# A change to a kernel

A Trainium2 kernel in raw Bass. Each change is traced through the code before it is run; then its result is given, and at the end why.

## The inputs

From the reference program:

~~~python
D_MODEL = 2048
BATCH = 1
SEQ = 256
DEPTH = 1
HEAD_DIM = 128
N_ATTN_HEADS = 8
ATTN_WIDTH = N_ATTN_HEADS * HEAD_DIM
CONV_CHANNELS = D_MODEL - ATTN_WIDTH
CONV_GROUPS = 8
MIX_WIDTH = ATTN_WIDTH + CONV_CHANNELS
IN_COLS = 3 * ATTN_WIDTH + 2 * CONV_CHANNELS
MOBA_BLOCK = 256
MOBA_TOPK = 3
Q_CHUNK = 64
CONV_WIDTH = 31
D_FF = 4 * D_MODEL
RMS_EPS = 1e-6
LN_EPS = 1e-5
DEPTH_2 = 2
GRID_W = 64
CTX_LEN = 256
HALF_DIM = HEAD_DIM // 2
AXIS_FREQS = HEAD_DIM // 4
ROPE_THETA = 10000.0
N_HEADS_A = 8
N_KV_A = 2
N_HEADS_B = 8
N_KV_B = 2
G_A = N_HEADS_A // N_KV_A
G_B = N_HEADS_B // N_KV_B
Q_BLOCK = 128
WINDOW = 128
BAND = Q_BLOCK + 2 * WINDOW
ATTN_SCALE = HEAD_DIM ** -0.5
NEG_INF = -1e30
Q_W = (N_HEADS_A + N_HEADS_B) * HEAD_DIM
KV_A_W = N_KV_A * HEAD_DIM
KV_B_W = N_KV_B * HEAD_DIM
KV_W = 2 * KV_A_W + 2 * KV_B_W
ATTN_WIDTH_2 = Q_W
EVEN_IN = Q_W + KV_W + ATTN_WIDTH_2
POOL_WIDTH = D_MODEL
POOL_SIZES = (2, 4, 8, 16)
N_POOL_GROUPS = len(POOL_SIZES)
EPS = 1e-6
def setup_inputs(seed=0):
    out = dict(first_inputs(seed))
    for name, value in second_inputs(seed + 1).items():
        if name != "x":
            out[name + "_2"] = value
    return out
def setup_inputs(seed=0):
    import zlib
    import numpy as np
    out = dict(_drawn_inputs(seed))
    spreads = {}
    factors = {'g_mix_pre': 2.945,
     'b_glu': 3.598,
     'ln_conv_g': 3.406,
     'ln_conv_b': 4.214,
     'g_mix_post': 3.649,
     'g_ffn_pre': 4.186,
     'g_ffn_post': 4.714,
     'ev_mod_b_2': 3.235,
     'ev_pre_g_2': 5.105,
     'ev_post_g_2': 22.478,
     'ev_q_norm_2': 8.0,
     'ev_k_norm_2': 8.0,
     'ev_sink_2': 8.0,
     'od_mod_b_2': 4.494,
     'od_pre_g_2': 4.745,
     'od_post_g_2': 23.053,
     'od_pool_scale_2': 3.255}
    for name, (base, spread) in spreads.items():
        noise = np.random.default_rng([zlib.crc32(name.encode()), seed]).standard_normal(out[name].shape)
        drawn = base * np.exp(spread * noise) if base else spread * noise
        out[name] = __import__('jax').numpy.asarray(drawn.astype(out[name].dtype))
    for name, factor in factors.items():
        out[name] = (out[name] * factor).astype(out[name].dtype)
    return out
~~~

## The kernel

This version passes the check below. Parts that the changes do not touch are left out, as marked.

~~~python
import math
from contextlib import ExitStack
import numpy as np
import concourse.bass as bass
import concourse.mybir as mybir
F32 = mybir.dt.float32
F32R = mybir.dt.float32r
ACT = mybir.ActivationFunctionType
ALU = mybir.AluOpType
AX = mybir.AxisListType
P = 128
T = 256
TT = T // P
D = 2048
KT = D // P
BW = 512
NBLK = D // BW
STEPS = 8
KPS = KT // STEPS
SLOTS = 4
FT = BW // P
HEADS = 8
HD = 128
CONV_TILES = 8
TAPS = 31
# ... lines 26 to 28 left out
LN_EPS = 1e-5
POOL_PAD = 16
POOL_SIZES = (2, 4, 8, 16)
WINDOW = 128
GRID_W = 64
# ... lines 34 to 37 left out
            ("odu", 4, 4), ("odg", 4, 4), ("pool", 1, 4), ("odo", 4, 4)]
BLOCK, ACC = {}, {}
_b = _a = 0
for _name, _nb, _na in PRODUCTS:
# ... lines 42 to 47 stand in the diff
_n = _l = 0
for _name, _v in MOD_UNITS:
    MOD_STEP0[_name] = _n
    MOD_LOAD0[_name] = _l
# ... lines 52 to 66 left out
HPAD = T + PAD
UPAD = T + 2 * POOL_PAD
def build_program(nc, io, out):
# ... lines 70 to 73 left out
    tok = lambda ap: ap.rearrange("(t p) n -> p t n", p=P)
    with ExitStack() as ctx:
        def sb(name, shape, dt=F32):
            return ctx.enter_context(nc.sbuf_tensor(name, shape, dt))
        def sem(name):
            return ctx.enter_context(nc.semaphore(name))
        raw = sb("raw", [P, 4, 4, BW])
        w_hi = sb("w_hi", [P, SLOTS, KPS, BW], F32R)
        w_lo = sb("w_lo", [P, SLOTS, KPS, BW], F32R)
# ... lines 83 to 86 left out
        b_hi = sb("b_hi", [P, KT, T], F32R)
        b_lo = sb("b_lo", [P, KT, T], F32R)
# ... lines 89 to 91 left out
        ones = sb("ones", [P, P])
# ... lines 93 to 100 left out
        ssq_part = sb("ssq_part", [P, TT, NBLK])
# ... lines 102 to 104 left out
        ln_rstd = sb("ln_rstd", [P, T])
        EV_GATE, EV_SHIFT, EV_SHIFT_C, EV_SCALE, EV_SCALE_C, OD_SHIFT, OD_SCALE, OD_GATE = range(8)
        acc = [ctx.enter_context(nc.psum_tensor(f"acc{i}", [P, 1024], F32)) for i in range(2)]
        aux = ctx.enter_context(nc.psum_tensor("aux", [P, 4, 512], F32))
        h_dram = nc.dram_tensor("h_spill", (T, D), F32, kind="Internal").ap()
        def view(off, *shape):
            n = math.prod(shape)
            v = scratch[:, off:off + n]
            if len(shape) == 2:
                v = v.rearrange("p (a b) -> p a b", a=shape[0])
            elif len(shape) == 3:
                v = v.rearrange("p (a b c) -> p a b c", a=shape[0], b=shape[1])
            return v
        Y = view(R0, TT, D)
        X = view(R1, TT, D)
        grow = view(R2, D)
        junk = view(R3, 512).bitcast(mybir.dt.bfloat16).rearrange("p (t n) -> p t n", t=TT)
        qk_T = view(R0, 2 * HEADS, T)
        conv_in = view(R1, CONV_TILES, HPAD)
        v_tok1 = view(R1 + CONV_TILES * HPAD, TT, HEADS * HD)
        o = R1 + CONV_TILES * HPAD + TT * HEADS * HD
        sig = view(o, FT, T)
        prob1 = view(o, 2, TT, T)
# ... lines 128 to 135 stand in the diff
        ff_sum = Y
        relu = view(R2, FT, T)
        hid = view(R2 + FT * T, FT, T)
        q_T = view(R0, 16, T)
# ... lines 140 to 165 left out
        raw_in = [sem(f"raw_in{q}") for q in range(4)]
        hi_ready = sem("hi_ready")
        split_done = sem("split_done")
        step_done = sem("step_done")
        acc_free = sem("acc_free")
# ... lines 171 to 177 left out
        x_in = sem("x_in")
        grow_in = sem("grow_in")
# ... lines 180 to 194 left out
        conv_sq_ready = sem("conv_sq_ready")
        ln_sum = sem("ln_sum")
        ln_act = sem("ln_act")
        conv_hi = sem("conv_hi")
        conv_ready = sem("conv_ready")
        heads_hi = sem("heads_hi")
        heads_ready = sem("heads_ready")
        q_staged = sem("q_staged")
        v_staged = sem("v_staged")
        scores = sem("scores")
# ... lines 205 to 207 left out
        exp_done = sem("exp_done")
# ... lines 209 to 213 left out
        pv_done = sem("pv_done")
        head_copied = sem("head_copied")
        head_out = sem("head_out")
        y_squared = sem("y_squared")
# ... lines 218 to 240 left out
        def span(i, n):
            return slice(i, i + n) if isinstance(i, int) else bass.ds(i, n)
# ... lines 243 to 248 left out
        def _(sp):
            def load_block(b, w, row_tile, column):
                for q in range(4):
                    sp.wait_ge(split_done, 8 * b + 2 * q + 2)
                    sp.dma_start(raw[:, q], w[:, row_tile(4 * q), column]).then_inc(raw_in[q], 16)
            def rows(first=0):
                return lambda k: slice(first + k, first + k + 4)
            for tt in range(TT):
                sp.dma_start(X[:, tt, :], io["x"][tt * P:(tt + 1) * P, :]).then_inc(x_first[tt], 16)
            sp.dma_start(ident[:], io["ident"]).then_inc(const_in, 16)
            sp.dma_start(cols[:], io["cols"]).then_inc(const_in, 16)
            sp.dma_start(quad[:], io["quad"]).then_inc(const_in, 16)
            sp.dma_start(qk_gain[:, 0, :], io["q_norm"].partition_broadcast(P)).then_inc(const_in, 16)
            sp.dma_start(qk_gain[:, 1, :], io["k_norm"].partition_broadcast(P)).then_inc(const_in, 16)
            sp.dma_start(table[:, 0:512], io["dist_neg"]).then_inc(table_in, 16)
            W = weights["w_in"]
            with sp.Fori(0, 2) as i:
                for par, c0 in ((0, 4096), (1, 3072)):
                    load_block(BLOCK["u"] + 2 * i + par, W, rows(), bass.ds(c0 + BW * i, BW))
            with sp.Fori(0, 2) as half:
# ... lines 269 to 282 stand in the diff
                    load_block(b, weights["w_ff1"], rows(), span(D * g + BW * i, BW))
                else:
                    load_block(b, weights["w_ff2"], lambda k: span(KT * g + k, 4), span(BW * i, BW))
            with sp.Fori(0, FF_GROUPS - 1) as g:
# ... lines 287 to 294 left out
            sp.dma_start(grow, io["g_ffn_post"].partition_broadcast(P)).then_inc(grow_in, 16)
            sp.dma_start(table[:], io["ev_table"]).then_inc(table_in, 16)
            with sp.Fori(1, 4) as i:
                ff_block(g, 1, i)
            W = weights["ev_w_in"]
            load_block(BLOCK["evq"], W, rows(), slice(0, BW))
            sp.wait_ge(h_ready, 8)
            sp.dma_start(tok(h_dram), X).then_inc(h_out, 16)
            sp.wait_ge(ssq_ready, 10)
            sp.dma_start(Y, tok(io["ctx"])).then_inc(x_in, 16)
# ... lines 305 to 310 left out
            W = weights["ev_w_out"]
# ... lines 312 to 318 left out
            W = weights["od_w_in"]
# ... lines 320 to 324 left out
            for n in range(2 * TT):
                tt, half = n // 2, slice(D // 2 * (n % 2), D // 2 * (n % 2 + 1))
                sp.wait_ge(h_ready, 13 + n)
                sp.dma_start(out[tt * P:(tt + 1) * P, half], X[:, tt, half]).then_inc(out_done, 16)
            sp.wait_ge(out_done, 16 * 2 * TT)
        @block.gpsimd
        def _(pool):
            nc.gpsimd.memset(ones[:], 1.0).then_inc(ones_ready, 1)
# ... lines 333 to 337 left out
            def first_loads(unit, layer, part, turned=None):
                for half in range(2):
                    before = MOD_STEP0[unit] + (half - 1) * (MOD_VECTORS[unit] if half else 1)
                    if before > 0:
                        pool.wait_ge(mod_acc, before)
# ... lines 343 to 346 left out
            def load_mod(unit, layer, part, first, last):
                if last == first + 1:
                    for half in range(2):
                        load_half(unit, layer, part, first, half)
                else:
                    with pool.Fori(first, last) as kt:
# ... lines 353 to 375 stand in the diff
            load_mod("ev_shift", "ev", 0, 1, KT)
            first_loads("ev_scale", "ev", 1)
            load_mod("ev_scale", "ev", 1, 1, KT)
            first_loads("od_scale", "od", 1, "ev_scale")
            load_mod("od_scale", "od", 1, 1, KT // 2 + 1)
            def stage_q(h, par):
                if not isinstance(h, int) or h >= 2:
                    pool.wait_ge(scores, HEAD2 + h - 1)
                nc.gpsimd.tensor_copy(q_stage2[:, par, :], q_T[:, span(h, 1), :].rearrange("p a t -> p (a t)")).then_inc(q_staged, 1)
            def head_slots(i, slots, loads=True):
                for j in slots:
                    stage_q(4 * i + j + 1, (j + 1) % 2)
                    if j == 0:
                        pool.wait_ge(pv_done, HEAD2 + 4 * i + 2)
                        nc.gpsimd.tensor_copy(v_stage2, v_tok2[:, :, span(i * HD, HD)]).then_inc(v_staged, 1)
# ... lines 391 to 402 left out
        def _(act):
            def split_hi(b, steps):
                for s in steps:
                    act.wait_ge(step_done, 8 * b + s + 1)
                    if s % 2 == 0:
                        act.wait_ge(raw_in[s // 2], 16 * (b + 1))
                    nc.scalar.activation(w_hi[:, s % SLOTS], raw[:, s // 2, KPS * (s % 2):KPS * (s % 2) + KPS, :],
                                         ACT.Copy).then_inc(hi_ready, 1)
            def run_ahead(b):
                split_hi(b, range(4, 8))
                split_hi(b + 1, range(4))
            def most_ahead(b):
                split_hi(b, range(4, 8))
                split_hi(b + 1, range(2))
# ... lines 417 to 445 left out
            def row_block(name, i, par):
                block_done(BLOCK[name] + i)
                act.wait_ge(acc_free, 2 + ACC[name] + i)
                for tt in range(TT):
                    nc.scalar.activation(junk[:, tt, :], acc[par][:, BW * tt:BW * (tt + 1)], ACT.Square,
                                         accum_out=ssq_part[:, tt, span(i, 1)]).then_inc(y_squared, 1)
            def residual_squares(post):
                for n in range(2 * TT):
                    tt, half = n // 2, slice(D // 2 * (n % 2), D // 2 * (n % 2 + 1))
                    act.wait_ge(h_ready, 4 * {1: 0, 3: 1, 6: 2}[post] + n + 1)
                    nc.scalar.activation(Y[:, tt, half], X[:, tt, half], ACT.Square,
                                         accum_out=ssq_part[:, tt, n % 2:n % 2 + 1]).then_inc(ssq_ready, 1)
# ... lines 458 to 477 left out
            def qkv_read(n):
                half, part = n // 3, n % 3
                block_done(QKV + n)
                a2 = acc[n % 2][:, :]
                if part < 2:
                    e = nc.scalar.activation(qk_T[:, HEADS * part + FT * half:HEADS * part + FT * (half + 1), :],
                                             a2.rearrange("p (f t) -> p f t", f=FT), ACT.Copy)
                else:
                    e = nc.scalar.activation(v_tok1[:, :, BW * half:BW * (half + 1)], a2.rearrange("p (t n) -> p t n", t=TT), ACT.Copy)
                e.then_inc(acc_free, 1)
# ... lines 488 to 496 stand in the diff
                if m >= 1:
# ... lines 498 to 504 stand in the diff
                        e = nc.scalar.activation(prob1[:, p, tt, :], score1[p][:, T * tt:T * (tt + 1)], ACT.Exp,
                                                 bias=soft[:, p, 2 + tt:3 + tt], scale=SCALE, accum_out=soft[:, p, 4 + tt:5 + tt])
                    e.then_inc(exp_done, 1)
                    act.wait_ge(inv_ready, m + 1)
# ... lines 509 to 516 stand in the diff
                        act.wait_ge(heads_ready, m - 2)
                    nc.scalar.activation(head_o[:, 1 - p, :], aux[:, 3, 0:T], ACT.Copy).then_inc(head_copied, 1)
# ... lines 519 to 538 stand in the diff
                                         scale=col("ln_g", k)).then_inc(conv_sq_ready, 1)
# ... lines 540 to 556 stand in the diff
            root(2)
            norm_scaled(1, col("g_ffn_pre", 0, KT), a_hi)
            def ff_hidden(g):
                with act.Fori(0, 2) as i:
                    for par in range(2):
# ... lines 562 to 568 left out
                        nc.scalar.activation(b_hi[:, bass.ds(4 * bi, FT), :], hid, ACT.Copy).then_inc(hid_hi, 1)
            def ff_squares(g, bi):
                act.wait_ge(acc_free, 2 + ACC["ff"] + 8 * g + 4 + bi + 1)
                act.wait_ge(ff_squared, 4 * g + bi + 1)
                for tt in range(TT):
                    e = nc.scalar.activation(junk[:, tt, :], ff_sum[:, tt, span(BW * bi, BW)], ACT.Square,
                                             accum_out=ssq_part[:, tt, span(bi, 1)])
# ... lines 576 to 664 left out
            def head_slots(i, windowed, first=False):
                for j in range(4):
# ... lines 667 to 676 left out
                    for tt in range(TT):
                        e = nc.scalar.activation(prob2[:, p, tt, :], score2[p][:, 512 * tt:512 * (tt + 1)], ACT.Exp,
                                                 bias=soft[:, p, 2 + tt:3 + tt], scale=SCALE,
                                                 accum_out=soft[:, p, 4 + tt:5 + tt])
# ... lines 681 to 760 left out
        def _(dve):
            chain = [0]
            def link(ins):
                chain[0] += 1
                ins.then_inc(dve_self, 1)
                dve.wait_ge(dve_self, chain[0])
            def split_lo(b, steps):
                for s in steps:
                    dve.wait_ge(hi_ready, 8 * b + s + 1)
                    nc.vector.tensor_tensor(w_lo[:, s % SLOTS], raw[:, s // 2, KPS * (s % 2):KPS * (s % 2) + KPS, :],
                                            w_hi[:, s % SLOTS].bitcast(F32), ALU.subtract).then_inc(split_done, 1)
            def run_ahead(b, between=None):
                for m in range(4):
                    split_lo(b + (m >= 2), (4, 5) if m == 0 else (6, 7) if m == 1 else (0, 1) if m == 2 else (2, 3))
                    if between:
                        between(m)
            def most_ahead(b, between=None):
                for m in range(3):
                    split_lo(b + (m >= 2), (4, 5) if m == 0 else (6, 7) if m == 1 else (0, 1))
                    if between:
                        between(m)
# ... lines 782 to 795 left out
            def halves(unit, h0, n):
                for h in range(h0, h0 + n):
                    mod_step(unit, h // 2, h % 2)
            def three(unit, kt0):
                return lambda m: halves(unit, 2 * kt0 + (0, 2, 3, 5)[m], (2, 1, 2, 1)[m])
            def each(unit, h0, counts):
                return lambda m: halves(unit, h0 + sum(counts[:m]), counts[m])
# ... lines 803 to 855 left out
            tap_now = [0]
            def conv_taps(n):
                for o in range(tap_now[0], min(tap_now[0] + n, CONV_TILES * TAPS)):
                    pair, t, c = o // (2 * TAPS), o % (2 * TAPS) // 2, o % 2
                    ct = 2 * pair + c
                    src, y, w = conv_in[:, ct, t:t + T], conv_y[:, ct, :], col("w_dw", TAPS * ct + t)
                    if t == 0:
                        e = nc.vector.tensor_scalar(y, src, w, col("b_dw", ct), ALU.mult, ALU.add)
                    else:
                        dve.wait_ge(conv_tap, o - 1)
                        e = nc.vector.scalar_tensor_tensor(y, src, w, y, ALU.mult, ALU.add)
                    e.then_inc(conv_tap, 1)
                tap_now[0] += n
# ... lines 869 to 875 stand in the diff
                    e = nc.vector.scalar_tensor_tensor(conv_in[:, FT * i + f, PAD:HPAD], acc[1][:, T * f:T * (f + 1)],
                                                       col("b_glu", FT * i + f), sig[:, f, :], ALU.add, ALU.mult)
                e.then_inc(acc_free, 1)
                dve.wait_ge(acc_free, 2 + ACC["u"] + 2 * i + 2)
            QKV = BLOCK["qkv"]
# ... lines 881 to 888 stand in the diff
                s3 = score1[p].rearrange("p (t k) -> p t k", t=TT)
                if m < HEADS:
                    dve.wait_ge(scores, m + 1)
                    nc.vector.scalar_tensor_tensor(s3, dist_neg, col("slope", m), s3, ALU.mult, ALU.add).then_inc(biased, 1)
                    dve.wait_ge(biased, m + 1)
                    nc.vector.tensor_reduce(soft[:, p, 0:2], s3, AX.X, ALU.max).then_inc(head_max, 1)
# ... lines 895 to 959 stand in the diff
                        nc.vector.scalar_tensor_tensor(X[:, tt, half], Y[:, tt, half], norm_s[:, 6 + tt:7 + tt], X[:, tt, half],
                                                       ALU.mult, ALU.add).then_inc(h_ready, 1)
            def post_norm(n, meanwhile=None):
# ... lines 963 to 965 left out
            def residual_norm(n, squares, next_block):
                dve.wait_ge(ssq_ready, squares)
# ... lines 968 to 971 left out
            dve.wait_ge(x_in, 16)
            dve.wait_ge(acc_free, 2 + ACC["ff"])
            post_norm(1)
            residual_norm(2, 6, BLOCK["ff"])
# ... lines 976 to 985 stand in the diff
                        elif m and 3 * (n - 8) + m <= 2 * KT:
                            halves("ev_shift", 3 * (n - 8) + m - 1, 1)
                        elif n == 18 and m == 3:
# ... lines 989 to 1109 left out
            def head_slots(i, windowed, first=False):
                for j in range(4):
# ... lines 1112 to 1134 left out
                    for tt in range(TT):
                        nc.vector.tensor_scalar(prob2[:, p, tt, :], prob2[:, p, tt, :], soft[:, p, tt:tt + 1], None,
                                                ALU.mult).then_inc(prob_ready, 1)
# ... lines 1138 to 1150 left out
            def evo_mods(n):
                if n == 0:
                    return lambda m: mod_turn("od_scale", 0, 0, 3, raw_temp) if m == 2 else None
                return each("od_gate", 4 * (n - 1), (1, 1, 0) if n == 3 else (1, 1, 1, 1))
            for n in range(4):
# ... lines 1156 to 1162 stand in the diff
            mod_out(3, [(OD_SCALE, col("od_mod_b", KT, KT))])
            link(nc.vector.scalar_tensor_tensor(mod_cols[:, OD_SCALE, :], mod_cols[:, OD_SCALE, :], 1.0, col("od_pre_g", 0, KT),
                                                ALU.add, ALU.mult))
            residual_norm(7, 16, BLOCK["odu"])
# ... lines 1167 to 1170 left out
            def pool_windows(g):
                size = POOL_SIZES[g]
                bufs = (win_a, win_b)
                def add(level):
                    w, out_of = 2 ** (level + 1), 8 - 2 ** level
                    lo, hi = POOL_PAD - out_of, POOL_PAD + T + out_of
# ... lines 1177 to 1210 left out
            dve.wait_ge(acc_free, 2 + ACC["pool"])
            for g in range(4):
                split_lo(b + (g >= 2), range(4 + 2 * g, 6 + 2 * g) if g < 2 else range(2 * g - 4, 2 * g - 2))
                dve.wait_ge(step_done, 4 + 8 * b + 2 * (g + 1))
# ... lines 1215 to 1227 left out
            for n in range(4):
                b = BLOCK["odo"] + n
                split_lo(b, range(4, 8))
                if b < LAST_BLOCK:
# ... lines 1232 to 1238 stand in the diff
        def _(pe):
            def step_feature(b, s, a2, hi, lo, first=None):
                first = s == 0 if first is None else first
                for t in range(KPS):
                    k = KPS * s + t
                    for f in range(FT):
                        o = a2[:, T * f:T * (f + 1)]
                        wh = w_hi[:, s % SLOTS, t, P * f:P * (f + 1)]
                        wl = w_lo[:, s % SLOTS, t, P * f:P * (f + 1)]
                        nc.tensor.matmul(o, wh, hi[:, k, :], start=first and t == 0 and f % 2 == 0, stop=False, skip_group_check=True)
# ... lines 1249 to 1263 stand in the diff
                pe.wait_ge(acc_free, a + 1)
                for s in range(STEPS):
                    if ready is not None:
                        pe.wait_ge(ready, base + (KPS * s + KPS - 1) // per + 1)
                    pe.wait_ge(split_done, 8 * b + s + 9)
                    form(b, s, acc[par][:, :], hi, lo).then_inc(step_done, 1)
# ... lines 1270 to 1294 left out
            pe.sem_inc(step_done, SLOTS)
            pe.sem_inc(pv_done, 2)
# ... lines 1297 to 1302 left out
            def qkv_step(n, s):
                b = BLOCK["qkv"] + n
                if s == 0:
                    pe.wait_ge(acc_free, ACC["qkv"] + n + 1)
                pe.wait_ge(split_done, 8 * b + s + 9)
                form = step_feature if n % 3 < 2 else step_tokens
                form(b, s, acc[n % 2][:, :], a_hi, a_lo).then_inc(step_done, 1)
# ... lines 1310 to 1323 stand in the diff
                    pe.wait_ge(prob_ready, TT * m)
                    if m >= 2:
                        pe.wait_ge(prob_T_ready, m - 1)
                    for k in range(TT):
                        for tt in range(TT):
# ... lines 1329 to 1367 stand in the diff
                with pe.Fori(g0, g0 + groups) as g:
                    with pe.Fori(0, 2) as i:
                        for par in range(2):
                            bi = 8 * g + 2 * i + par
# ... lines 1372 to 1397 left out
            for m in range(2):
                b = BLOCK["evkv"] + m
                pe.wait_ge(acc_free, ACC["evkv"] + 2 * m + 2)
                pe.wait_ge(a_ready, 4 * KT)
                for s in range(STEPS):
                    pe.wait_ge(split_done, 8 * b + s + 9)
                    step_tokens(b, s, acc[0][:, :], a_hi, a_lo)
                    step_tokens(b, s, acc[1][:, :], b_hi, b_lo).then_inc(step_done, 1)
# ... lines 1406 to 1408 left out
            pe.wait_ge(acc_free, 2 + ACC["evz"])
            Z = BLOCK["evz"]
            def prob_transposes(h, j, half):
                p = j % 2
                pe.wait_ge(prob_ready, TT * (HEAD2 + h + 1))
                if half or not isinstance(h, int) or h > 0:
                    pe.wait_ge(prob_T_ready, HEADS + 2 * h + half)
                for k in range(2):
                    for tt in range(TT):
                        e = nc.tensor.transpose(aux[:, 2, T * k + P * tt:T * k + P * (tt + 1)],
# ... lines 1419 to 1425 stand in the diff
                    e = nc.tensor.matmul(aux[:, 3, 0:T], v_stage2[:, k, :], prob_T2[:, k, :], start=k == 0, stop=k == 3)
                e.then_inc(pv_done, 1)
            def z_step(i, s):
                pe.wait_ge(split_done, 8 * (Z + i) + s + 9)
                step_feature(Z + i, s, acc[0][:, :], a_hi, a_lo).then_inc(step_done, 1)
            def head_slots(i, first=False):
# ... lines 1432 to 1438 stand in the diff
                    e.then_inc(scores, 1)
                    if before:
                        prob_transposes(h - 1, j + 1, 0)
                    if j == 0 and not first:
                        pe.wait_ge(acc_free, 2 + ACC["evz"] + i)
# ... lines 1444 to 1455 left out
            def gate_rows(g):
                for j in range(4):
                    pe.wait_ge(diag_ready, 4 * g + j + 1)
                    nc.tensor.matmul(aux[:, j, :], ones[:], grow[:, BW * j:BW * (j + 1)], start=True, stop=True).then_inc(row_sum, 1)
            pe.wait_ge(acc_free, 2 + ACC["evo"])
# ... lines 1461 to 1489 left out
def shape_constants():
# ... lines 1491 to 1497 left out
    column = (pos % GRID_W).astype(np.float32)
# ... lines 1499 to 1512 left out
def kernel(**inputs):
# ... lines 1514 to 1517 left out
    def column(v):
# ... lines 1519 to 1541 left out
    io = {n[3:]: nc.dram_tensor(n, v.shape, mybir.dt.from_np(v.dtype), kind="ExternalInput").ap() for n, v in arrays.items()}
# ... lines 1543 to 1546 left out
~~~

## The check

Each version is built for the chip and then run in the instruction-level simulator with its race detector on. The run must end, and the outputs must be finite and agree with the reference within bounds. A version can fail by a data race, a semaphore race, a deadlock, NaN or inf, wrong values, a read of memory that it has not written, or a refusal by the build. The simulator fills memory that was never written with NaN and refuses most reads of bytes that still belong to an earlier tile.

## Change 1, to the kernel above

~~~diff
--- before.py
+++ after.py
@@ -42,6 +42,9 @@
     BLOCK[_name], ACC[_name] = _b, _a
     _b, _a = _b + _nb, _a + _na
 LAST_BLOCK = _b - 1
+OUT_UNITS = [(0, 0), (1, 0), (2, 0), (0, 1), (1, 1), (2, 1),
+             (0, 2), (0, 3), (1, 2), (1, 3), (2, 2), (2, 3), (3, 0), (3, 1), (3, 2), (3, 3)]
+OUT_ENDS = [2 * max(u for u, (c, q) in enumerate(OUT_UNITS) if c == i) + 2 for i in range(NBLK)]
 MOD_UNITS = [("ev_gate", 1), ("od_shift", 1), ("ev_shift", 2), ("ev_scale", 2), ("od_scale", 1), ("od_gate", 1)]
 MOD_VECTORS = dict(MOD_UNITS)
 MOD_STEP0, MOD_LOAD0, MOD_END, TURN_END = {}, {}, {}, {}
@@ -128,8 +131,9 @@
         token_diag = ln_rstd[:].rearrange("p (t n) -> p t n", t=TT)
         score1 = [aux[:, i, :] for i in range(2)]
         prob_T1 = view(o + 4 * T, TT, T)
-        q_stage1 = view(o + 6 * T, 2, T)
-        v_stage1 = view(o + 8 * T, 2, TT, HD)
+        out_acc = [acc[0][:, :], acc[1][:, :], aux[:, 0:2, :].rearrange("p a n -> p (a n)"), acc[1][:, :]]
+        ln_mean = aux[:, 2, 0:T]
+        ln_var = aux[:, 3, 0:T]
         head_o = table[:, 512:1024].rearrange("p (b t) -> p b t", b=2)
         conv_y = mod_sum[:, 1, :].rearrange("p (c t) -> p c t", c=CONV_TILES)
         conv_sq = view(R1, CONV_TILES, T)
@@ -269,14 +273,16 @@
                 for part in range(3):
                     load_block(BLOCK["qkv"] + 3 * half + part, W, rows(), bass.ds(BW * half + 1024 * part, BW))
             W = weights["w_out"]
-            load_block(BLOCK["out"], W, rows(), slice(0, BW))
-            sp.wait_ge(heads_ready, 8)
-            sp.dma_start(grow, io["g_mix_post"].partition_broadcast(P)).then_inc(grow_in, 16)
-            load_block(BLOCK["out"] + 1, W, rows(), slice(BW, 2 * BW))
-            sp.wait_ge(conv_ready, 8)
-            sp.dma_start(X, tok(io["x"])).then_inc(x_in, 16)
-            with sp.Fori(2, 4) as i:
-                load_block(BLOCK["out"] + i, W, rows(), bass.ds(BW * i, BW))
+            for u, (column, quarter) in enumerate(OUT_UNITS):
+                sp.wait_ge(split_done, 8 * BLOCK["out"] + 2 * u + 2)
+                sp.dma_start(raw[:, u % 4], W[:, 4 * quarter:4 * quarter + 4, BW * column:BW * (column + 1)]
+                             ).then_inc(raw_in[u % 4], 16)
+                if u == 8:
+                    sp.wait_ge(heads_ready, 8)
+                    sp.dma_start(grow, io["g_mix_post"].partition_broadcast(P)).then_inc(grow_in, 16)
+                if u == 11:
+                    sp.wait_ge(conv_ready, 8)
+                    sp.dma_start(X, tok(io["x"])).then_inc(x_in, 16)
             def ff_block(g, half, i):
                 b = BLOCK["ff"] + 8 * g + 4 * half + i
                 if half == 0:
@@ -353,23 +359,7 @@
                         for half in range(2):
                             load_half(unit, layer, part, kt, half)
             first_loads("ev_gate", "ev", 2)
-            load_mod("ev_gate", "ev", 2, 1, 7)
-            def stage_q1(h):
-                if h >= 2:
-                    pool.wait_ge(scores, h - 1)
-                nc.gpsimd.tensor_copy(q_stage1[:, h % 2, :], qk_T[:, h, :]).then_inc(q_staged, 1)
-            pool.wait_ge(acc_free, 2 + ACC["qkv"] + 3)
-            stage_q1(0)
-            for h in range(HEADS):
-                if h == HEADS // 2 - 1:
-                    pool.wait_ge(acc_free, 2 + ACC["qkv"] + 6)
-                if h < HEADS - 1:
-                    stage_q1(h + 1)
-                pool.wait_ge(pv_done, h + 1)
-                nc.gpsimd.tensor_copy(v_stage1[:, h % 2], v_tok1[:, :, h * HD:(h + 1) * HD]).then_inc(v_staged, 1)
-                if h in (1, 3):
-                    load_mod("ev_gate", "ev", 2, 7 + h // 2, 8 + h // 2)
-            load_mod("ev_gate", "ev", 2, 9, KT)
+            load_mod("ev_gate", "ev", 2, 1, KT)
             first_loads("od_shift", "od", 0)
             load_mod("od_shift", "od", 0, 1, KT)
             first_loads("ev_shift", "ev", 0)
@@ -488,9 +478,8 @@
             for n in range(3):
                 run_ahead(QKV + n)
                 qkv_read(n)
-            def ahead1(m, ks):
-                for k in ks:
-                    f = 6 * m + k + SLOTS
+            def ahead1(steps):
+                for f in steps:
                     split_hi(QKV + 3 + f // STEPS, [f % STEPS])
             def head_slot1(m):
                 p = m % 2
@@ -498,7 +487,7 @@
                     act.wait_ge(prob_tr, m)
                     nc.scalar.activation(prob_T1, aux[:, 2, :].rearrange("p (k t) -> p k t", t=T), ACT.Copy).then_inc(prob_T_ready, 1)
                 if m < 4:
-                    ahead1(m, [0])
+                    ahead1([6 * m + 4])
                 if m < HEADS:
                     act.wait_ge(neg_max, m + 1)
                     for tt in range(TT):
@@ -509,8 +498,7 @@
                     for tt in range(TT):
                         nc.scalar.activation(prob1[:, p, tt, :], prob1[:, p, tt, :], ACT.Copy,
                                              scale=soft[:, p, tt:tt + 1]).then_inc(prob_ready, 1)
-                if m < 4:
-                    ahead1(m, [1, 2, 3])
+                ahead1([6 * m + 5, 6 * m + 6, 6 * m + 7] if m < 4 else [24 + m])
                 if m >= 1:
                     act.wait_ge(pv_done, m + 2)
                     if m >= 3:
@@ -519,20 +507,19 @@
                     act.wait_ge(head_copied, m)
                     nc.scalar.activation(b_hi[:, m - 1, :], head_o[:, 1 - p, :], ACT.Copy).then_inc(heads_hi, 1)
                 if m < 4:
-                    ahead1(m, [4, 5])
+                    ahead1([6 * m + 8, 6 * m + 9])
                 if 1 <= m < 4:
                     qkv_read(2 + m)
-            for m in range(HEADS):
-                if m == HEADS - 1:
-                    act.wait_ge(ln_act, 1)
-                    nc.scalar.activation(conv_sq, conv_y, ACT.Square).then_inc(conv_sq_ready, 1)
+            for m in range(HEADS + 1):
                 head_slot1(m)
-            head_slot1(HEADS)
+            ahead1([33])
+            act.wait_ge(ln_act, 1)
+            nc.scalar.activation(conv_sq, conv_y, ACT.Square).then_inc(conv_sq_ready, 1)
+            ahead1([34, 35, 36])
             act.wait_ge(ln_act, 2)
             nc.scalar.activation(ln_rstd[:], ln_rstd[:], ACT.Sqrt).then_inc(conv_sq_ready, 1)
+            ahead1([37])
             act.wait_ge(ln_act, 3)
-            b = BLOCK["out"]
-            split_hi(b, (4, 5))
             for k in range(CONV_TILES + 1):
                 if k < CONV_TILES:
                     nc.scalar.activation(conv_sq[:, k, :], conv_y[:, k, :], ACT.Silu, bias=col("ln_b", k),
@@ -540,17 +527,21 @@
                 if k:
                     act.wait_ge(conv_sq_ready, 2 + k)
                     nc.scalar.activation(b_hi[:, HEADS + k - 1, :], conv_sq[:, k - 1, :], ACT.Copy).then_inc(conv_hi, 1)
-                if k in (2, 5):
-                    split_hi(b, (6,) if k == 2 else (7,))
+                if k in (3, 6):
+                    ahead1([37 + k // 3])
+            def out_block(i):
+                act.wait_ge(step_done, 4 + 8 * BLOCK["out"] + OUT_ENDS[i])
+                act.wait_ge(acc_free, 2 + ACC["out"] + i)
+                for tt in range(TT):
+                    nc.scalar.activation(junk[:, tt, :], out_acc[i][:, BW * tt:BW * (tt + 1)], ACT.Square,
+                                         accum_out=ssq_part[:, tt, i:i + 1]).then_inc(y_squared, 1)
             load_root()
-            split_hi(b + 1, range(4))
-            row_block("out", 0, 0)
-            for n in range(1, 4):
-                if n < 3:
-                    run_ahead(b + n)
-                else:
-                    most_ahead(b + n)
-                row_block("out", n, n % 2)
+            b = BLOCK["out"]
+            for i in range(3):
+                ahead1(range(40 + 4 * i, 44 + 4 * i))
+                out_block(i)
+            ahead1(range(52, 58))
+            out_block(3)
             root(1)
             split_hi(b + 4, (2, 3))
             residual_squares(1)
@@ -869,7 +860,7 @@
             for i in range(2):
                 b = BLOCK["u"] + 2 * i
                 run_ahead(b, three("ev_gate", 0) if i == 0 else lambda m: conv_taps(7))
-                run_ahead(b + 1, three("ev_gate", 3) if i == 0 else lambda m: conv_taps(7))
+                run_ahead(b + 1, each("ev_gate", 6, (2, 2, 2, 2)) if i == 0 else lambda m: conv_taps(7))
                 block_done(b + 1)
                 dve.wait_ge(acc_free, 2 + ACC["u"] + 2 * i + 1)
                 for f in range(FT):
@@ -881,8 +872,7 @@
             for n in range(3):
                 run_ahead(QKV + n, lambda m: conv_taps(7))
             dve.wait_ge(table_in, 16)
-            def ahead1(m, k):
-                f = 6 * m + k + SLOTS
+            def ahead1(f):
                 split_lo(QKV + 3 + f // STEPS, [f % STEPS])
             def head_slot1(m):
                 p = m % 2
@@ -895,65 +885,68 @@
                     dve.wait_ge(head_max, m + 1)
                     nc.vector.tensor_scalar(soft[:, p, 2:4], soft[:, p, 0:2], -SCALE, None, ALU.mult).then_inc(neg_max, 1)
                 if m < 4:
-                    ahead1(m, 0)
+                    ahead1(6 * m + 4)
+                    conv_taps(3)
+                elif m < 7:
                     conv_taps(3)
                 if m < HEADS:
                     dve.wait_ge(exp_done, m + 1)
                     nc.vector.reciprocal(soft[:, p, 0:2], soft[:, p, 4:6]).then_inc(inv_ready, 1)
-                for k in range(1, 6) if m < 4 else ():
-                    ahead1(m, k)
-                    conv_taps(4)
-                    if k == 3:
-                        halves("ev_gate", 12 + m, 1)
-                if 4 <= m < 6:
-                    conv_taps((CONV_TILES * TAPS - tap_now[0]) // (6 - m))
+                if m < 4:
+                    for k in range(1, 6):
+                        ahead1(6 * m + k + 4)
+                        conv_taps(4)
+                else:
+                    ahead1(24 + m)
+                    if m < 7:
+                        conv_taps((CONV_TILES * TAPS - tap_now[0]) // (7 - m) - 3 * (m < 6))
                 if m >= 1:
                     dve.wait_ge(heads_hi, m)
                     nc.vector.tensor_tensor(b_lo[:, m - 1, :], head_o[:, 1 - p, :], b_hi[:, m - 1, :].bitcast(F32),
                                             ALU.subtract).then_inc(heads_ready, 1)
-            for m in range(HEADS - 1):
+            for m in range(HEADS + 1):
                 head_slot1(m)
-            halves("ev_gate", 16, 2)
+            ahead1(33)
             dve.wait_ge(conv_tap, CONV_TILES * TAPS)
             dve.wait_ge(ln_sum, 1)
-            link(nc.vector.tensor_scalar(ln_rstd[:], acc[0][:, 0:T], 1.0 / 1024, None, ALU.mult))
+            link(nc.vector.tensor_scalar(ln_rstd[:], ln_mean, 1.0 / 1024, None, ALU.mult))
             nc.vector.tensor_tensor(conv_y, conv_y, ln_rstd[:].unsqueeze(1).to_broadcast([P, CONV_TILES, T]),
                                     ALU.subtract).then_inc(ln_act, 1)
-            head_slot1(HEADS - 1)
+            ahead1(34)
+            halves("ev_gate", 14, 2)
+            ahead1(35)
             dve.wait_ge(ln_act, 1)
             dve.wait_ge(ln_sum, 2)
-            nc.vector.tensor_scalar(ln_rstd[:], acc[1][:, 0:T], 1.0 / 1024, LN_EPS, ALU.mult, ALU.add).then_inc(ln_act, 1)
-            head_slot1(HEADS)
-            halves("ev_gate", 18, 2)
+            nc.vector.tensor_scalar(ln_rstd[:], ln_var, 1.0 / 1024, LN_EPS, ALU.mult, ALU.add).then_inc(ln_act, 1)
+            ahead1(36)
             dve.wait_ge(conv_sq_ready, 2)
             link(nc.vector.reciprocal(ln_rstd[:], ln_rstd[:]))
             nc.vector.tensor_tensor(conv_y, conv_y, ln_rstd[:].unsqueeze(1).to_broadcast([P, CONV_TILES, T]),
                                     ALU.mult).then_inc(ln_act, 1)
-            b = BLOCK["out"]
-            split_lo(b, (4,))
+            ahead1(37)
             for k in range(CONV_TILES):
                 dve.wait_ge(conv_hi, k + 1)
                 nc.vector.tensor_tensor(b_lo[:, HEADS + k, :], conv_sq[:, k, :], b_hi[:, HEADS + k, :].bitcast(F32),
                                         ALU.subtract).then_inc(conv_ready, 1)
-                if k in (1, 3, 5):
-                    split_lo(b, (5 + k // 2,))
-            def gained(name, before, i, par):
+                if k in (3, 6):
+                    ahead1(37 + k // 3)
+            def gained(squares, i, source):
                 for tt in range(TT):
-                    dve.wait_ge(y_squared, 2 * (NBLK * before + i) + tt + 1)
-                    e = nc.vector.tensor_tensor(Y[:, tt, span(BW * i, BW)], acc[par][:, BW * tt:BW * (tt + 1)],
+                    dve.wait_ge(y_squared, squares + tt + 1)
+                    e = nc.vector.tensor_tensor(Y[:, tt, span(BW * i, BW)], source[:, BW * tt:BW * (tt + 1)],
                                                 grow[:, span(BW * i, BW)], ALU.mult)
                 e.then_inc(acc_free, 1)
-            split_lo(b + 1, (0, 1))
-            halves("ev_gate", 20, 1)
-            split_lo(b + 1, (2, 3))
-            halves("ev_gate", 21, 1)
             dve.wait_ge(grow_in, 16)
-            gained("out", 0, 0, 0)
-            for n in range(1, 4):
-                (run_ahead if n < 3 else most_ahead)(
-                    b + n, (None, each("ev_gate", 22, (2, 1, 1, 0)), each("ev_gate", 26, (2, 1, 1, 0)),
-                            each("ev_gate", 30, (1, 0, 1)))[n])
-                gained("out", 0, n, n % 2)
+            for i in range(3):
+                for f in range(40 + 4 * i, 44 + 4 * i):
+                    ahead1(f)
+                    if f % 2:
+                        halves("ev_gate", 16 + 2 * i + f % 4 // 2, 1)
+                gained(2 * i, i, out_acc[i])
+            for f in range(52, 58):
+                ahead1(f)
+                halves("ev_gate", 22 + (0, 1, 3, 4, 6, 7)[f - 52], (1, 2, 1, 2, 1, 1)[f - 52])
+            gained(6, 3, out_acc[3])
             def add_to_residual():
                 for tt in range(TT):
                     for half in (slice(0, D // 2), slice(D // 2, D)):
@@ -976,10 +969,16 @@
             norm_scaled(1, col("g_ffn_pre", 0, KT), a_hi, a_lo)
             def ff_mods(n):
                 def go(m):
-                    if n < 8:
-                        if n == 0 and m == 0:
+                    if n == 0:
+                        if m < 2:
+                            halves("ev_gate", 30 + m, 1)
+                        elif m == 2:
                             mod_turn("ev_gate", 0, 1, 0, ff_temp)
-                        halves("od_shift", 4 * n + m, 1)
+                        else:
+                            halves("od_shift", 0, 1)
+                    elif n < 8:
+                        extra = min(n, 3)
+                        halves("od_shift", 4 * n - 3 + m + (extra if m else extra - (n < 4)), 2 if m == 0 and n < 4 else 1)
                     elif n < 19:
                         if n == 8 and m == 0:
                             mod_turn("od_shift", 0, 0, 0, ff_temp)
@@ -1156,7 +1155,7 @@
                 (run_ahead if n < 3 else most_ahead)(BLOCK["evo"] + n, evo_mods(n))
                 if n == 0:
                     dve.wait_ge(row_ready, 4)
-                gained("evo", 1, n, n % 2)
+                gained(2 * (NBLK + n), n, acc[n % 2])
             dve.wait_ge(x_in, 48)
             dve.wait_ge(acc_free, 2 + ACC["odu"])
             post_norm(6)
@@ -1232,7 +1231,7 @@
                     split_lo(b + 1, range(4))
                 if n == 0:
                     dve.wait_ge(row_ready, 8)
-                gained("odo", 2, n, n % 2)
+                gained(2 * (2 * NBLK + n), n, acc[n % 2])
             dve.wait_ge(acc_free, 2 + ACC["odo"] + 4)
             post_norm(8)
         @block.tensor
@@ -1249,15 +1248,16 @@
                         nc.tensor.matmul(o, wh, lo[:, k, :], start=False, stop=False, skip_group_check=True)
                         last = nc.tensor.matmul(o, wl, hi[:, k, :], start=False, stop=t == KPS - 1, skip_group_check=True)
                 return last
-            def step_tokens(b, s, a2, hi, lo):
+            def step_tokens(b, s, a2, hi, lo, slot=None):
+                slot = s % SLOTS if slot is None else slot
                 for t in range(KPS):
                     k = KPS * s + t
                     for tt in range(TT):
                         o = a2[:, BW * tt:BW * (tt + 1)]
                         ah = hi[:, k, P * tt:P * (tt + 1)]
-                        nc.tensor.matmul(o, ah, w_hi[:, s % SLOTS, t, :], start=s == 0 and t == 0, stop=False)
-                        nc.tensor.matmul(o, ah, w_lo[:, s % SLOTS, t, :], start=False, stop=False)
-                        last = nc.tensor.matmul(o, lo[:, k, P * tt:P * (tt + 1)], w_hi[:, s % SLOTS, t, :],
+                        nc.tensor.matmul(o, ah, w_hi[:, slot, t, :], start=s == 0 and t == 0, stop=False, skip_group_check=True)
+                        nc.tensor.matmul(o, ah, w_lo[:, slot, t, :], start=False, stop=False, skip_group_check=True)
+                        last = nc.tensor.matmul(o, lo[:, k, P * tt:P * (tt + 1)], w_hi[:, slot, t, :], skip_group_check=True,
                                                 start=False, stop=s == STEPS - 1 and t == KPS - 1)
                 return last
             def product(b, a, par, form, hi, lo, ready=None, per=1, base=0):
@@ -1310,14 +1310,28 @@
             for n in range(3):
                 for s in range(STEPS):
                     qkv_step(n, s)
+            def out_step(n):
+                column, quarter = OUT_UNITS[n // 2]
+                s = 2 * quarter + n % 2
+                pe.wait_ge(heads_ready if s < 4 else conv_ready, KPS * (s % 4) + KPS)
+                if s == 0:
+                    if column == 2:
+                        pe.wait_ge(exp_done, HEADS)
+                    else:
+                        pe.wait_ge(acc_free, ACC["out"] + (1, 2, 3, 4)[column])
+                pe.wait_ge(split_done, 8 * BLOCK["out"] + n + 9)
+                step_tokens(BLOCK["out"], s, out_acc[column], b_hi, b_lo, n % SLOTS).then_inc(step_done, 1)
             def head_slot1(m):
                 p = m % 2
                 if m < HEADS:
+                    if m == 0:
+                        pe.wait_ge(acc_free, 2 + ACC["qkv"] + 2)
                     if m == 4:
-                        pe.wait_ge(acc_free, 2 + ACC["qkv"] + 6)
-                    pe.wait_ge(q_staged, m + 1)
+                        pe.wait_ge(acc_free, 2 + ACC["qkv"] + 5)
+                    if m >= 2:
+                        pe.wait_ge(exp_done, m - 1)
                     for tt in range(TT):
-                        e = nc.tensor.matmul(score1[p][:, T * tt:T * (tt + 1)], q_stage1[:, p, P * tt:P * (tt + 1)],
+                        e = nc.tensor.matmul(score1[p][:, T * tt:T * (tt + 1)], qk_T[:, m, P * tt:P * (tt + 1)],
                                              qk_T[:, HEADS + m, :], start=True, stop=True)
                     e.then_inc(scores, 1)
                 if m >= 1:
@@ -1329,39 +1343,38 @@
                             e = nc.tensor.transpose(aux[:, 2, T * k + P * tt:T * k + P * (tt + 1)],
                                                     prob1[:, 1 - p, tt, P * k:P * (k + 1)], ident[:])
                     e.then_inc(prob_tr, 1)
-                for k in range(3) if m < 4 else ():
-                    qkv_step(3 + (6 * m + k) // STEPS, (6 * m + k) % STEPS)
+                if m < 4:
+                    for k in range(3):
+                        qkv_step(3 + (6 * m + k) // STEPS, (6 * m + k) % STEPS)
+                else:
+                    out_step(m - 4)
                 if m >= 1:
-                    pe.wait_ge(v_staged, m)
+                    pe.wait_ge(acc_free, 2 + ACC["qkv"] + (3 if m <= HEADS // 2 else 6))
                     pe.wait_ge(prob_T_ready, m)
                     if m >= 2:
                         pe.wait_ge(head_copied, m - 1)
                     for k in range(TT):
-                        e = nc.tensor.matmul(aux[:, 3, 0:T], v_stage1[:, 1 - p, k, :], prob_T1[:, k, :], start=k == 0, stop=k == TT - 1)
+                        e = nc.tensor.matmul(aux[:, 3, 0:T], v_tok1[:, k, HD * (m - 1):HD * m], prob_T1[:, k, :],
+                                             start=k == 0, stop=k == TT - 1)
                     e.then_inc(pv_done, 1)
                 for k in range(3, 6) if m < 4 else ():
                     qkv_step(3 + (6 * m + k) // STEPS, (6 * m + k) % STEPS)
-            def channel_sums(which, rows):
+            def channel_sums(sums, rows):
                 for k in range(CONV_TILES):
-                    e = nc.tensor.matmul(acc[which][:, 0:T], ones[:], rows[:, k, :], start=k == 0, stop=k == CONV_TILES - 1)
+                    e = nc.tensor.matmul(sums, ones[:], rows[:, k, :], start=k == 0, stop=k == CONV_TILES - 1)
                 e.then_inc(ln_sum, 1)
-            for m in range(HEADS - 1):
+            for m in range(HEADS + 1):
                 head_slot1(m)
+            out_step(5)
             pe.wait_ge(conv_tap, CONV_TILES * TAPS)
-            channel_sums(0, conv_y)
-            head_slot1(HEADS - 1)
+            channel_sums(ln_mean, conv_y)
+            for n in range(6, 9):
+                out_step(n)
             pe.wait_ge(conv_sq_ready, 1)
-            channel_sums(1, conv_sq)
-            head_slot1(HEADS)
-            pe.wait_ge(ln_act, 2)
-            with pe.Fori(0, 2) as i:
-                for par in range(2):
-                    n = 2 * i + par
-                    pe.wait_ge(acc_free, ACC["out"] + n + 1)
-                    for s in range(STEPS):
-                        pe.wait_ge(heads_ready if s < 4 else conv_ready, KPS * (s % 4) + KPS)
-                        pe.wait_ge(split_done, 8 * (BLOCK["out"] + n) + s + 9)
-                        step_tokens(BLOCK["out"] + n, s, acc[par][:, :], b_hi, b_lo).then_inc(step_done, 1)
+            pe.wait_ge(head_copied, HEADS)
+            channel_sums(ln_var, conv_sq)
+            for n in range(9, 32):
+                out_step(n)
             transposes(1, X)
             pe.wait_ge(a_ready, 2 * KT)
             for g0, groups, unit in ((0, 2, "od_shift"), (2, 1, "ev_shift"), (3, 1, "ev_scale")):
@@ -1419,7 +1432,7 @@
                                                 prob2[:, p, tt, P * (2 * half + k):P * (2 * half + k + 1)], ident[:])
                 e.then_inc(prob_tr, 1)
             def weigh_v(h, i):
-                pe.wait_ge(v_staged, HEADS + i + 1)
+                pe.wait_ge(v_staged, i + 1)
                 pe.wait_ge(prob_T_ready, HEADS + 2 * h + 2)
                 pe.wait_ge(head_out, 2 + h)
                 for k in range(4):
@@ -1432,7 +1445,7 @@
                 for j in range(4):
                     h = 4 * i + j
                     before = not first or j >= 1
-                    pe.wait_ge(q_staged, HEADS + h + 1)
+                    pe.wait_ge(q_staged, h + 1)
                     for tt in range(TT):
                         e = nc.tensor.matmul(score2[j % 2][:, 512 * tt:512 * (tt + 1)], q_stage2[:, j % 2, P * tt:P * (tt + 1)],
                                              k_T[:, span(i, 1), :].rearrange("p a t -> p (a t)"), start=True, stop=True)
~~~

### Trace

1. Hunks in order.
   - Module: `OUT_UNITS` and `OUT_ENDS` are new.
   - Views: `q_stage1` and `v_stage1` go. `out_acc` adds aux banks 0-1 for column 2, `ln_mean` is aux bank 2, `ln_var` aux bank 3.
   - SP: the w_out loads go unit by unit, with `grow` after u=8 and `X` after u=11.
   - Pool: layer-1 staging goes; ev_gate loads run straight 1..KT.
   - ACT: `ahead1` takes flat step numbers; conv_sq moves after all the heads; `out_block` replaces `row_block` for "out".
   - DVE: taps, ev_gate halves, LN sources, `gained` and `ff_mods` are rescheduled.
   - PE: `step_tokens` gets a slot, `out_step` is new, scores and PV read `qk_T`/`v_tok1` directly, LN sums go to aux.
   - PE layer 2: the `v_staged` and `q_staged` bases drop by HEADS.

2. Unit data. Out step n has f = 24+n, unit n//2. ACT uses b = QKV+3+f//8 and s = f%8, so raw quarter (f%8)//2 = u%4, as SP writes it. The count `16 * (b + 1)` matches one load per quarter per four units. PE takes s = 2*quarter + n%2, so k = 4*quarter + 2*(n%2) + t, matching rows `4 * quarter`. Slot n%4 equals f%8%4. n=0, 13 (unit 6, s=5, f=37) and 31 (s=7, f=55) all agree.

3. Raw reuse. SP waits `8*OUT + 2*u + 2`. With the offset of 8 that PE's `+ 9` shows, this means both steps of unit u-4 are split. The hi read precedes the lo split through `hi_ready`. Closed.

4. Accumulation order. Column 0 is units 0,3,6,7; column 1 is 1,4,8,9; column 2 is 2,5,10,11; column 3 is 12-15. Quarters ascend in each, so start comes only on s=0, t=0. Does interleaving clear another column's written bits? The Trainium skill's PSUM page limits the clear to the bank and quadrants written, and each (column, tt) in progress has its own bank. `OUT_ENDS` = 16, 20, 24, 32, right for those units.

5. Accumulator reuse. Column 0 waits `ACC["out"] + 1`, which is 2+ACC[qkv]+5: qkv reads 0..4 done, so acc[0] (n=4) is free. Column 1 waits for all six. Column 3 waits `ACC["out"] + 4`, two gained columns, so acc[1] is drained. Column 2 waits `exp_done` 8: the exps of every head are complete, and DVE's bias and max come before them through `neg_max`. Banks 0-1 are free.

6. LN banks. Before the `ln_mean` sums PE has waited `prob_T_ready` 8, so ACT has left bank 2. Before `ln_var` it waits `head_copied` 8, so bank 3 is free. DVE reads each after `ln_sum`. Removing `pe.wait_ge(ln_act, 2)` is harmless here, since the sums no longer sit in acc[0] or acc[1].

7. Direct reads by PE. Who orders `qk_T`? At m=0 the wait 2+ACC[qkv]+2 covers q and k of half 0; at m=4 the +5 covers n=3,4. PV waits +3 for heads 0..3 and +6 for 4..7; `qkv_read(5)` comes at ACT slot 3, before PE slot 5 needs it. The operands are F32 views in SBUF, stationary width 128. Score reuse is held by `exp_done` m-1, the exp of head m-2. Every byte has its writer awaited.

8. Deadlock in the head slots. ACT slot 4 does f=28, needing step f=24, which is `out_step(0)` in PE slot 4. That needs split 24 (DVE slot 3 does 22..27) and heads_ready 2, from slot 2. `out_step(1)` in slot 5 needs heads_ready 4, given at DVE slot 4 after PE's PV of slot 4. `out_step(4)` in slot 8 needs exp_done 8 and split 28. ACT's f=32 then needs step 28, which precedes PV in slot 8. No cycle.

9. After the heads. PE does n=5 (split 29), the mean sums, n=6,7,8 (splits 30,31,32; heads_ready up to 8), the variance sums, then n=9 (split 33).
   - ACT 33 needs out 5; 34-36 need out 6-8; 37 needs out 9. DVE reads `ln_sum` 2 after splits 34 and 35, while PE needs only 32 for n=8. The sqrt follows ACT's 36, so ln_act 3 is reachable.
   - f=38 and 39 need outs 10 and 11, which use heads only. n=12 wants conv_ready 2 and split 36. DVE at k=3 waits conv_hi 4, which ACT issues at k=4, after its hi 38.
   - This part runs through.

10. Output tail. i=0: f=43 needs out 15, which needs conv_ready 8, already issued. i=1: 44..47 need outs 16..19. i=2: 48..51 need outs 20..23. f=52 needs out 24, which needs two gained columns; they precede it in DVE order. f=56,57 are ff block 0, steps 0 and 1, followed by `split_hi(b + 4, (2, 3))`. The `gained` thresholds 2i and 6 match two squares per column; the later bases 8+2n and 16+2n equal the old ones.

11. SP blocking. The heads_ready 8 wait follows unit 8, but the heads need only f=32, unit 4. The conv_ready 8 wait follows unit 11; conv needs f=39, unit 7. Unit 8 itself needs split 33, which DVE does before the LN work. `grow` and `X` overwrite scratch only after all heads, and all conv reads, are finished.

12. Taps. 56 in u and 84 in qkv give 140; four slots of 23 give 232; slot 4 adds 3+1, slot 5 adds 3+1, slot 6 adds 3+5: 248. Negative counts do not occur. conv_sq is written after ln_act 1, past the last conv_in read.

13. Modulation halves of ev_gate: 0-5, 6-13, 14-15, 16-21, then 22, 23-24, 25, 26-27, 28, 29, then 30 and 31 in ff block 0. The turn comes at m=2, then od_shift 0. Block 1 gives 1-5, block 2 gives 6-10, block 3 gives 11-15, block 4 16-19, block 7 28-31. Each once and in order. The bodies of `mod_step`, `mod_turn` and `load_half` are left out; the printed order does not contradict them.

14. Stage counts. With layer-1 staging gone, Pool's first layer-2 increment makes q_staged and v_staged 1, and PE waits `h + 1` and `i + 1`. The `scores` and `pv_done` waits keep HEAD2, and those semaphores still count the layer-1 heads.

15. Weighing. No printed line yields a fault. The riskiest new access is column 2 writing aux banks 0-1 while the last heads finish; `pe.wait_ge(exp_done, HEADS)` closes it. What stays open is the left-out code around the moved ev_gate turn and later users of aux. The forecast is a pass.

Verdict before the run: it passes the check (chance of passing: 84 in 100).

### Result

The version passed the check. It also gave the right result on a Trainium2 chip.

## Why change 1 passed

A near version failed with a data race:

~~~text
PsumBankConflict: PSUM bank conflict (core 0): Activation READ(aux) and the earlier PE WRITE(aux) both use PSUM bank 7, partitions 0-31, and nothing orders them: the earlier instruction is PE instruction #1900 and engine Activation is only synchronized with PE instructions through #1884.
Prior Instruction I-8529 :  PE Matmult out=[dt.float32@aux_set+1792:[[2048, 128], [1, 256]]] in=[dt.float32@mod_sum_set+2816:[[4096, 128], [1, 256]], dt.float32@ones_set:[[128, 128], [1, 128]]] start_tensor_calc=False stop_tensor_calc=False tile_size=(128, 128) tile_position=(0, 0) 
[cut]
~~~

From that version to this one:

~~~diff
--- before.py
+++ after.py
@@ -133,6 +133,6 @@
         prob_T1 = view(o + 4 * T, TT, T)
         out_acc = [acc[0][:, :], acc[1][:, :], aux[:, 0:2, :].rearrange("p a n -> p (a n)"), acc[1][:, :]]
-        ln_mean = aux[:, 3, T:2 * T]
-        ln_var = aux[:, 2, 0:T]
+        ln_mean = aux[:, 2, 0:T]
+        ln_var = aux[:, 3, 0:T]
         head_o = table[:, 512:1024].rearrange("p (b t) -> p b t", b=2)
         conv_y = mod_sum[:, 1, :].rearrange("p (c t) -> p c t", c=CONV_TILES)
@@ -1372,4 +1372,5 @@
                 out_step(n)
             pe.wait_ge(conv_sq_ready, 1)
+            pe.wait_ge(head_copied, HEADS)
             channel_sums(ln_var, conv_sq)
             for n in range(9, 32):
~~~

The weak place is the move of the layer-norm sums out of `acc[0]` and `acc[1]` into `aux`, beside the attention heads. The mean goes to `aux[:, 2, 0:T]`. ACT's last read there is the `prob_T1` copy of slot 8. PE has already waited `prob_T_ready` 8 before that slot's PV product, so the later `channel_sums(ln_mean, conv_y)` is ordered. The variance goes to `aux[:, 3, 0:T]`, which ACT reads for `head_o`. `pe.wait_ge(head_copied, HEADS)` covers that read, where the eighth increment is the last head's copy; `pe.wait_ge(conv_sq_ready, 1)` just before it already does too, since ACT issues that Square after all the heads.

The near version had `ln_mean = aux[:, 3, T:2 * T]` with no such wait. The message agrees: +1792 is 3*512 + 256, and `mod_sum_set+2816` is 2048 + 3*256, tile k=3 of `conv_y`. So the named PE write is a mean-sum matmul. It does not name the ACT instruction; likely it is the copy of `aux[:, 3, 0:T]`, which follows the last `pv_done`. Different columns give no protection, because the message counts the conflict by bank and partitions. The Trainium skill's PSUM page states the same rule by bank and quadrant, reads against writes included. The kernel before the change kept the sums in the `acc` banks, away from that copy.

The trace in hindsight. The forecast was right. Step 6 decided it: it names both waits, and both counts of 8 recount correctly.

Step 11 is false in "only after all heads, and all conv reads, are finished". `grow` waits only `heads_ready` 8, while the normalisation, SiLU and later conv splits can still be running; only `X` waits `conv_ready` 8. The offset R2 of `grow` is left out.

Step 15 ranks the column 2 write as riskiest, while the near run failed in the banks of step 6. The pass settles the doubts about the moved ev_gate halves and later users of `aux` for the values checked. Steps 13 and 14 lean on left-out bodies.

To carry over. When a PE sum is moved into a PSUM bank that another engine still reads, even at other columns, find that engine's last read of the bank and the PE wait that covers it before the first matmul of the sum.
